# A change to a kernel

A Trainium2 kernel in Tile for eight cores. Each change is traced through the code before it is run; then its result is given, and at the end why.

## The inputs

From the reference program:

~~~python
D_MODEL = 1024
BATCH = 1
SEQ = 1024
DEPTH = 2
N_META = 16
BLOCK = 128
PAD = BLOCK - N_META
WINDOW = 128
ROPE_THETA = 10000.0
HEAD_DIM = 64
A_HEADS = 4
A_KV_HEADS = 2
A_WIDTH = A_HEADS * HEAD_DIM
B_HEADS = 4
B_QK_DIM = HEAD_DIM
B_V_DIM = 2 * HEAD_DIM
B_WIDTH = B_HEADS * B_V_DIM
C_HEADS = 4
C_DK = HEAD_DIM
C_DV = HEAD_DIM
C_WIDTH = C_HEADS * C_DV
C_CHUNK = 16
D_MIX = A_WIDTH + B_WIDTH + C_WIDTH
IN_SPLITS = (A_WIDTH, A_KV_HEADS * HEAD_DIM, A_KV_HEADS * HEAD_DIM, A_WIDTH,
             2 * B_HEADS * B_QK_DIM, 2 * B_HEADS * B_QK_DIM, B_WIDTH, B_WIDTH,
             C_HEADS * C_DK, C_WIDTH, C_HEADS * C_DK, C_HEADS * C_DK, C_WIDTH)
N_IN = sum(IN_SPLITS)
ALPHA = (2 * DEPTH) ** 0.25
BETA = (8 * DEPTH) ** -0.25
LN_EPS = 1e-5
RMS_EPS = 1e-6
NEG = -1e30
F_MIN = 1e-30
kernel_name = "hymba_style_bidir_hybrid_block"
_drawn_inputs = setup_float32
def setup_float32(seed: int = 0) -> dict:
    key = jax.random.key(0)
    ks = jax.random.split(key, 14)
    nrm = jax.random.normal
    return {
        "x": nrm(ks[0], (BATCH, SEQ, D_MODEL), jnp.float32),
        "meta": nrm(ks[1], (N_META, D_MODEL), jnp.float32),
        "emb_ln_g": 1.0 + 0.02 * nrm(ks[2], (D_MODEL,), jnp.float32),
        "emb_ln_b": 0.02 * nrm(ks[3], (D_MODEL,), jnp.float32),
        "w_in": nrm(ks[4], (DEPTH, D_MODEL, N_IN), jnp.float32) * D_MODEL ** -0.5,
        "w_out": nrm(ks[5], (DEPTH, D_MIX, D_MODEL), jnp.float32) * (D_MIX ** -0.5) * BETA,
        "a_sink": 0.5 * nrm(ks[6], (DEPTH, A_HEADS), jnp.float32),
        "b_lam": 0.1 * nrm(ks[7], (DEPTH, 4, B_QK_DIM), jnp.float32),
        "b_subln_w": 1.0 + 0.02 * nrm(ks[8], (DEPTH, B_WIDTH), jnp.float32),
        "c_lb_logits": 0.5 * nrm(ks[9], (DEPTH, C_HEADS * C_DK), jnp.float32),
        "c_norm_w": 1.0 + 0.02 * nrm(ks[10], (DEPTH, C_WIDTH), jnp.float32),
        "ln_g": 1.0 + 0.02 * nrm(ks[11], (DEPTH, D_MODEL), jnp.float32),
        "ln_b": 0.02 * nrm(ks[12], (DEPTH, D_MODEL), jnp.float32),
    }
def setup_float32(seed=0):
    import zlib
    import numpy as np
    out = dict(_drawn_inputs(seed))
    spreads = {}
    factors = {'meta': 3.306,
     'a_sink': 64.0,
     'b_subln_w': 23.769,
     'c_lb_logits': 6.551,
     'c_norm_w': 25.026}
    for name, (base, spread) in spreads.items():
        noise = np.random.default_rng([zlib.crc32(name.encode()), seed]).standard_normal(out[name].shape)
        drawn = base * np.exp(spread * noise) if base else spread * noise
        out[name] = __import__('jax').numpy.asarray(drawn.astype(out[name].dtype))
    for name, factor in factors.items():
        out[name] = (out[name] * factor).astype(out[name].dtype)
    return out
def setup_inputs():
    return {k: jnp.asarray(v).astype(jnp.bfloat16) for k, v in setup_float32(0).items()}
~~~

## The kernel

This version passes the check below. Parts that the changes do not touch are left out, as marked.

~~~python
import math
import numpy as np
import ml_dtypes
import concourse.bass as bass
from concourse import mybir
BF = mybir.dt.bfloat16
F32 = mybir.dt.float32
AF = mybir.ActivationFunctionType
ALU = mybir.AluOpType
AX = mybir.AxisListType
RG = [list(range(8))]
ET = mybir.EngineType
ORDERED = {ET.PE, ET.Activation, ET.DVE, ET.Pool, ET.SP}
D = 1024
NM = 16
# ... lines 16 to 26 left out
def _decay_sums(n):
# ... lines 28 to 30 left out
    for j in (1, 2, 3):
        out.append((u // 4 == s // 4) & (u > s) & (u % 4 <= j))
    for j in (1, 2, 3):
        out.append((u // 16 == s // 16) & (u > s) & ((u // 4) % 4 < j) & ((s // 4) % 4 < j))
    for m in (16, 32, 64):
        same = u // (2 * m) == s // (2 * m)
        second = (s // m) % 2 == 1
        out.append(same & np.where(second, (u // m % 2 == 1) & (u <= s), (u // m % 2 == 0) & (u > s)))
    return [o.astype(np.float32) for o in out]
def _constants():
# ... lines 41 to 54 left out
    swap = np.zeros((128, 128))
    swap[p ^ 32, p] = 1.0
# ... lines 57 to 69 left out
    ss = np.arange(128)[:, None]
    mi = ((ss // 4 == t // 4) & (ss <= t)).astype(np.float32)
    mm = ((ss // 16 == t // 16) & (ss // 4 < t // 4)).astype(np.float32)
    fl = lambda a: a[::-1, ::-1]
    mub = fl(((ss // 16 < t // 16)).astype(np.float32))
# ... lines 75 to 81 left out
    parts = [ident, swap, fw.reshape(128, -1), bw.reshape(128, -1), mfw.reshape(128, -1), mbw.reshape(128, -1),
             endf, endb, masks.reshape(128, -1), m16s.reshape(128, -1)]
    names = ["ident", "swap", "fw", "bw", "mfw", "mbw", "endf", "endb", "masks", "m16"]
# ... lines 85 to 118 left out
def kernel(tc, ins, outs):
    nc = tc.nc
    V, S, G, PE, SY = nc.vector, nc.scalar, nc.gpsimd, nc.tensor, nc.sync
# ... lines 122 to 127 left out
    with tc.sbuf_pool(name="const", bufs=1) as cp, tc.sbuf_pool(name="wts", bufs=1) as wp, \
            tc.sbuf_pool(name="act", bufs=1) as ap, tc.sbuf_pool(name="work", bufs=2) as kp, \
            tc.psum_pool(name="p2", bufs=2) as pp2, tc.psum_pool(name="p1", bufs=4) as pp1, \
            tc.manual_schedule(engines=ORDERED):
        def ps2(dt=F32):
            return pp2.tile([128, 1024], dt, name="ps2")
        def ps1():
            return pp1.tile([128, 512], F32, name="ps1")
# ... lines 136 to 151 left out
        S.dma_start(out=tab[:, 0:256], in_=dr["tab"][:, 0:256])
        def tb(n):
            o, w = off[n]
            return tab[:, o:o + w]
        ident = tb("ident")
# ... lines 157 to 204 left out
        class Exchange:
            def __init__(self, everies):
                self.cm = tc.collective(replica_groups=RG, shared_outs=[e[:] for e in everies], sems=len(everies))
                self.cc = self.cm.__enter__()
                self.left = list(zip(everies, self.cc.sems))
            def send(self, mine):
                every, sem = self.left.pop(0)
                inc = self.cc.remote_dma_broadcast_einops(every[:], mine[:], remote_sem=sem, repeat="R p f -> S p R f")
                self.cc.wait_inc(sem, inc, acquire=[every[:]])
                if not self.left:
                    self.cm.__exit__(None, None, None)
        every1s, every2s = [], []
        for l in range(2):
            every1s.append([ap.tile([128, 8, w], BF, name="every" + n_) for n_, w in (("K", 512), ("V", 512), ("A", 256))])
            every2s.append(ap.tile([128, 8, 260], BF, name="every2"))
        exchanges = [Exchange(every1s[0])]
        mone = cp.tile([128, 2], F32, name="mone")
        G.memset(mone[:], -1.0)
        def warm(p, n):
            for _ in range(n):
                PE.matmul(p[:, 0:512], zeros[:, 0:128], zeros[:], start=True, stop=True)
        warm(ps2(), 16)
# ... lines 227 to 257 left out
        def setup_small():
# ... lines 259 to 268 left out
        def setup_lb(step):
            if step == 0:
                V.tensor_tensor(lb1[:, 0, :], clb[:, 0, :], clb[:, 1, :], op=ALU.max)
            elif step == 1:
                for l in (1, 0):
                    G.tensor_tensor(lb1[:, l, :], clb[:, l, :], lb1[:, 0, :], op=ALU.subtract)
            elif step == 2:
                S.activation(lb1[:], lb1[:], AF.Exp)
            else:
                lbs = kp.tile([128, 256], F32, name="lbs", tag="f2", bufs=4)
                G.tensor_tensor(lbs[:], lb1[:, 0, :], lb1[:, 1, :], op=ALU.add)
                V.reciprocal(lbs[:], lbs[:])
                for l in range(2):
                    G.tensor_tensor(lb1[:, l, :], lb1[:, l, :], lbs[:], op=ALU.mult)
        def stats(src, n, tagp):
            st = kp.tile([128, 2, 6], F32, name="st" + tagp)
            for i in range(2):
                V.bn_stats(st[:n, i, :], src[:n, i * 512:(i + 1) * 512])
# ... lines 287 to 291 left out
        def layer_norm_out(dst, h):
# ... lines 293 to 297 left out
            for c in hs:
                V.scalar_tensor_tensor(dst[:, c], h[:, c], mv[:, 2:3], b[:, c], op0=ALU.mult, op1=ALU.add)
        def transpose_rows(dst, src, n, c0, k0, k1, on=None):
            p = pp1.tile([128, 8, 128], BF, name="ps1")
            for k in range(k0, k1):
                PE.transpose(p[:, k, 0:n], src[0:n, k * 128:(k + 1) * 128], ident[0:n, 0:n])
            if on is V:
                V.tensor_copy(dst[:, k0:k1, c0:c0 + n], p[:, k0:k1, 0:n])
            else:
                S.activation(dst[:, k0:k1, c0:c0 + n], p[:, k0:k1, 0:n], AF.Copy)
# ... lines 308 to 311 left out
        def norm_a(src, n, gb, tagp):
            mv = stats(src, n, tagp)
            hx = ap.tile([128, 8, n], BF, name="hT" + tagp)
            xh = kp.tile([n, D], BF, name="xh" + tagp, tag="hb" if n == 128 else "th", bufs=1)
            return dict(mv=mv, hx=hx, xh=xh, n=n, gb=gb, src=src)
        def norm_x(N):
            for i in range(2):
                c = slice(512 * i, 512 * i + 512)
                V.tensor_scalar(N["xh"][:, c], N["src"][:N["n"], c], N["mv"][:N["n"], 0:1], N["mv"][:N["n"], 2:3], op0=ALU.subtract, op1=ALU.mult)
        def norm_t(N):
            n, xh = N["n"], N["xh"]
            N["ps"] = []
            for i in range(2):
                p = pp1.tile([128, 4, 128], BF, name="ps1")
                N["ps"].append(p)
                for k in range(4):
                    PE.transpose(p[:, k, 0:n], xh[:, (4 * i + k) * 128:(4 * i + k + 1) * 128], ident[0:n, 0:n])
        def norm_e(N):
            hx, gb, ps, n = N["hx"], N["gb"], N.pop("ps"), N["n"]
# ... lines 331 to 336 left out
        def norm_rows(h, src, n, mv):
            nm = kp.tile([128, 1], F32, name="nmr")
            V.scalar_tensor_tensor(nm[:n], mv[:n, 0:1], -1.0, mv[:n, 2:3], op0=ALU.mult, op1=ALU.mult)
            S.activation(h[:n], src[:n], AF.Identity, scale=mv[:n, 2:3], bias=nm[:n])
# ... lines 341 to 347 left out
        sl = lambda a, w=128: slice(a, a + w)
        def behind(dma, ins_):
            tc.add_manual_dep(dma.ins, ins_.ins.name, sync, reason="behind the exchange")
        def proj_T(dst, W, cols, hx):
            for k in range(8):
                PE.matmul(dst, W[:, k, cols], hx[:, k, :], start=(k == 0), stop=(k == 7))
        def proj(dst, W, c0, w, hx):
            for k in range(8):
                PE.matmul(dst, hx[:, k, :], W[:, k, c0:c0 + w], start=(k == 0), stop=(k == 7))
        class Rope:
            def __init__(self, W, colss, hx, meta=False):
                n, w = len(colss), NM if meta else 128
                self.n, self.w, self.c0 = n, w, 128 if meta else 0
                tg = "m" if meta else ""
                p = ps1()
                pv = p[:, 0:n * w].rearrange("p (n t) -> p n t", n=n)
                for i, cs in enumerate(colss):
                    proj_T(pv[:, i, :], W, cs, hx)
# ... lines 366 to 375 stand in the diff
        def rms_rows(ss, n, nh, w, fac, c):
            G.tensor_scalar(ss, ss, fac / (w * c * c), 1e-6 / (c * c), op0=ALU.mult, op1=ALU.add)
            G.tensor_tensor(ss, ss, half[:n, 0:nh], op=ALU.pow)
        def layer(l, hT, W, mv, src, meta_in):
            last = l == 1
            Wk, Wc, Wq, Wg = W
            (everyK, everyV, everyA), every2 = every1s[l], every2s[l]
            cB, cC = 0.5 * (1.0 - lam_inits[l]), 0.25
            R = {}
            mineK = kp.tile([128, 512], BF, name="mineK", bufs=1)
            mineV = kp.tile([128, 512], BF, name="mineV", bufs=1)
            mineA = kp.tile([128, 256], BF, name="mineA", bufs=1)
            kmeta = kp.tile([128, 5, NM], BF, name="kmeta", bufs=1)
            vmeta = kp.tile([NM, 640], BF, name="vmeta", bufs=1)
            qTm = kp.tile([128, 6, NM], BF, name="qTm", bufs=1)
            qc = kp.tile([128, 2, TT], BF, name="qc", bufs=1)
            gt = kp.tile([128, D], BF, name="gt", bufs=1)
            gtm = kp.tile([NM, D], BF, name="gtm", bufs=1)
# ... lines 394 to 398 left out
            def put_k(i0):
                def put(t1, t2, n):
                    R["k"] = V.tensor_tensor(mk4[:, i0:i0 + n, :], t1[:, 0:n, :], t2[:, 0:n, :], op=ALU.add)
                return put
            def put_q(i0):
                def put(t1, t2, n):
# ... lines 405 to 407 left out
                return put
            def gates(n, hx, nd, tagp):
                w = 256 * nd
                pz = ps2()
# ... lines 412 to 415 left out
                if tagp == "o" and l:
                    S.preload_act_table_set("natural_log_exp_and_others")
# ... lines 418 to 433 left out
                else:
# ... lines 435 to 438 left out
                    for d in range(nd):
                        cs = slice(d * 256, d * 256 + 256)
                        G.tensor_tensor(kk[:n, cs], a[:n, cs], lb1[:n, 0, :], op=ALU.mult)
                        V.tensor_tensor(b[:n, cs], b[:n, cs], lb1[:n, 0, :], op=ALU.mult)
                        V.tensor_tensor(b[:n, cs], b[:n, cs], lb1[:n, 1, :], op=ALU.add)
# ... lines 444 to 452 left out
                pe = ps1()
                PE.matmul(pe[:n, 0:256], tb("endf")[0:n, 0:n], lf[:n, 0:256], start=True, stop=True)
                if nd == 2:
                    PE.matmul(pe[:n, 256:512], tb("endb")[0:n, 0:n], lf[:n, 256:512], start=True, stop=True)
# ... lines 457 to 461 left out
                pu = ps1()
                if tagp == "o":
# ... lines 464 to 466 left out
                    pl = ps1()
# ... lines 468 to 475 left out
                        V.tensor_copy(m2v[64 * q:64 * q + 64], puv[64 * q:64 * q + 64, :, 64 * q:64 * q + 64])
                    exchanges.pop().send(mine2)
                else:
                    for t in range(2):
                        PE.matmul(pu[:, t * 128:(t + 1) * 128], kh[:NM, t * 128:(t + 1) * 128], ic[:NM, t * 128:(t + 1) * 128], start=True, stop=True)
                    yield
                    um = R["um"] = kp.tile([128, 2, 64], BF, name="um", bufs=1)
                    puv = pu[:, 0:256].rearrange("p (t v) -> p t v", t=2)
                    for q in range(2):
                        V.tensor_copy(um[64 * q:64 * q + 64], puv[64 * q:64 * q + 64, :, 64 * q:64 * q + 64])
            def meta_values():
                p, p2 = ps1(), ps1()
                proj(p[:NM, :], Wk, 512, 512, R["hTm"])
                proj(p2[:NM, 0:128], Wk, 1152, 128, R["hTm"])
                S.activation(vmeta[:, 0:512], p[:NM, :], AF.Copy)
                S.activation(vmeta[:, 512:640], p2[:NM, 0:128], AF.Copy)
# ... lines 492 to 498 stand in the diff
                    G.tensor_copy(qmbd[r].rearrange("p (h x) -> p h x", h=4)[:, :, c * 16:c * 16 + 16], qTm[r, 0:4, :])
                    G.tensor_copy(qam[r, 2 * c:2 * c + 2, :], qTm[r, 4:6, :])
            def c_queries(hx, c0, w):
                pq = ps1()
                pqv = pq[:, 0:2 * w].rearrange("p (n t) -> p n t", n=2)
                for i in range(2):
                    proj_T(pqv[:, i, :], Wc, sl(i * 128), hx)
                th = kp.tile([128, D], BF, name="th", bufs=1)
                thq = th[:, 0:2 * w].rearrange("p (n t) -> p n t", n=2)
                S.activation(thq, pqv, AF.Tanh, scale=0.5)
                V.scalar_tensor_tensor(qc[:, :, c0:c0 + w], thq, 1.0, pqv, op0=ALU.add, op1=ALU.mult)
            def gates_proj(hx, n):
                p = R["gp", n] = ps2()
                for i in range(2):
                    proj(p[:n, i * 512:(i + 1) * 512], Wg, i * 512, 512, hx)
            def gates_tanh(g, n):
                p = R.pop(("gp", n))
                th = kp.tile([128, D], BF, name="th", bufs=1)
                for i in range(2):
                    cs = sl(i * 512, 512)
                    S.activation(th[:n, cs], p[:n, cs], AF.Tanh, scale=0.5)
                    V.scalar_tensor_tensor(g[:n, cs], th[:n, cs], 1.0, p[:n, cs], op0=ALU.add, op1=ALU.mult)
# ... lines 521 to 525 left out
            def b_meta_scores():
                pme = ps1()
                for i in range(8):
                    PE.matmul(pme[:, i * 16:i * 16 + 16], qz[:, i // 2, i % 2, :], kmeta[:, i // 2, :], start=True, stop=True)
                sme = R["sme"] = kp.tile([128, 8, NM], F32, name="sme", bufs=1)
                S.activation(sme[:].rearrange("p a b -> p (a b)"), pme[:, 0:128], AF.Copy)
                mxm = R["mxm"] = kp.tile([128, 8], F32, name="mxm", bufs=1)
                V.tensor_reduce(mxm[:], sme[:], axis=AX.X, op=ALU.max)
            def b_s(i):
                hh, c = i // 2, i % 2
                p = R["p", i] = ps2()
# ... lines 537 to 543 left out
            def b_exp(i):
                hh, c = i // 2, i % 2
                p, nb = R.pop(("p", i)), R.pop(("nb", i))
# ... lines 547 to 560 left out
            def b_t(hh):
                P, zz = R["P", hh]
                dg = R.pop(("dg", hh))
                po = R["po", hh] = ps1()
                pts = R["pT", hh] = [ps1(), ps1()]
                for g in range(2):
                    for k in range(4):
                        o, b = pts[g][:, k * 128:(k + 1) * 128], sl((4 * g + k) * 128)
                        PE.matmul(o, P[:, 0, b], ident, start=True, stop=False)
                        PE.matmul(o, P[:, 1, b], dg[:], start=False, stop=True)
                PE.matmul(po[:NM, 128:256], P[:, 0, 1024:1040], ident, start=True, stop=False)
                PE.matmul(po[:NM, 128:256], P[:, 1, 1024:1040], dg[:], start=False, stop=True)
            def b_te(hh, g):
# ... lines 574 to 580 left out
                else:
                    V.tensor_copy(av, pts[g][:])
                    V.tensor_copy(aT[:NM, 8, :], R["po", hh][:NM, 128:256])
            def b_av(hh):
                aT, po = R.pop(("aT", hh)), R["po", hh]
                R["zz", hh] = R.pop(("P", hh))[1]
                for k in range(8):
                    PE.matmul(po[:, 0:128], aT[:, k, :], everyV[:, k, hh * 128:hh * 128 + 128], start=(k == 0), stop=False)
                PE.matmul(po[:, 0:128], aT[:NM, 8, :], vBm[:, hh, :], start=False, stop=True)
            def b_sq(hh):
                po, zz = R["po", hh], R["zz", hh]
                sq = kp.tile([128, 128], BF, name="sq")
                S.activation(sq[:], po[:, 0:128], AF.Square, scale=zz[:, 6:7], accum_out=ss4[:, hh:hh + 1])
                S.activation(ob[:, hh, :], R.pop(("po", hh))[:, 0:128], AF.Copy)
# ... lines 595 to 601 left out
            def a_s(kv):
                p = R["pa", kv] = ps2()
# ... lines 604 to 616 left out
            def a_exp(kv):
                p, za = R.pop(("pa", kv)), R["za", kv]
# ... lines 619 to 627 left out
            def a_t(kv):
                PA = R.pop(("PA", kv))
                pT = pp1.tile([128, 8, 128], BF, name="ps1")
# ... lines 631 to 637 left out
            def a_av(kv):
                aT, za = R.pop(("aTa", kv)), R.pop(("za", kv))
                po = ps1()
                for j in range(2):
                    o = po[:, j * 64:j * 64 + 64]
# ... lines 643 to 645 left out
                for j in range(2):
                    cs = sl((2 * kv + j) * 64, 64)
                    V.scalar_tensor_tensor(y[:, cs], po[:, j * 64:j * 64 + 64], za[:, 3, j:j + 1], gt[:, cs], op0=ALU.mult, op1=ALU.mult)
            NT = T if last else TT
            def c_keys():
                kT = R["kT"] = kp.tile([128, 4, TT], BF, name="kT", bufs=1)
                R["EX"] = kp.tile([128, 4, NV, TT], BF, name="EX", bufs=1)
                pk = pp1.tile([128, 4, 256], BF, name="ps1")
                for t in range(4):
                    PE.transpose(pk[:, t, 0:128], R["kko"][:, t * 128:(t + 1) * 128], ident)
                    if not last:
                        PE.transpose(pk[:, t, 128:TT], R["kkm"][:NM, t * 128:(t + 1) * 128], ident[:NM, :NM])
                S.activation(kT[:, :, 0:NT], pk[:, :, 0:NT], AF.Copy)
            def c_sums(t):
                kT, EX, lf = R["kT"], R["EX"], R["lfo"]
                d = t // 2
                Tm = tb("fw" if d == 0 else "bw")
                ls = lf[:, t * 128:(t + 1) * 128]
                for v0, nv in ((0, 4), (4, 4), (8, 3)):
                    pa = ps1()
                    PE.matmul(pa[:, 0:nv * 128], ls, Tm[:, v0 * 128:(v0 + nv) * 128], start=True, stop=True)
                    if v0 == 8 and not last:
                        PE.matmul(pa[:, 384:512], R["lfm"][:NM, t * 128:(t + 1) * 128], tb("mfw" if d == 0 else "mbw")[:NM, :], start=True, stop=True)
                    S.activation(EX[:, t, v0:v0 + nv, 0:128], pa[:, 0:nv * 128].rearrange("p (v s) -> p v s", v=nv), AF.Exp)
                    if v0 == 8 and not last:
                        S.activation(EX[:, t, 0:8, 128:TT], pa[:, 384:512].rearrange("p (v s) -> p v s", v=8), AF.Exp)
            def c_scale(t, E1, E2):
                kT, EX = R["kT"], R["EX"]
                d = t // 2
                E1.tensor_tensor(EX[:, t, 2:8, 0:NT], EX[:, t, 2:8, 0:NT], kT[:, t:t + 1, 0:NT].broadcast_to([128, 6, NT]), op=ALU.mult)
                qv = qc[:, t % 2:t % 2 + 1, 0:NT]
                V.tensor_tensor(EX[:, t, 0:2, 0:NT], EX[:, t, 0:2, 0:NT], qv.broadcast_to([128, 2, NT]), op=ALU.mult)
                if t % 2:
                    for li, m in enumerate((16, 32, 64)):
                        for half_, f in ((1 - d, qc[:, :, 0:128]), (d, kT[:, t - 1:t + 1, 0:128])):
                            for b in range(64 // m):
                                lo = 2 * m * b + m * half_
                                e = EX[:, t - 1:t + 1, V_L + li, lo:lo + m]
                                E2.tensor_tensor(e, e, f[:, :, lo:lo + m], op=ALU.mult)
# ... lines 685 to 702 left out
            mkv = tb("masks").rearrange("p (m s) -> p m s", m=5)
            def c_scores():
                AT = R["AT"] = kp.tile([128, 3, 2, 4, 128], BF, name="AT", bufs=1)
                psi, psm = ps2(), ps2()
                siv = psi[:].rearrange("p (a t s) -> p a t s", a=2, t=4)
                smv = psm[:].rearrange("p (a t s) -> p a t s", a=2, t=4)
                small_scores(siv, smv, 0, 128)
                for i, sv in ((0, siv), (1, smv)):
                    for par in range(2):
                        V.tensor_tensor(AT[:, i, par].rearrange("p (d x) s -> p d x s", d=2), sv[:, par].rearrange("p (d x) s -> p d x s", d=2),
                                        mkv[:, 2 * i:2 * i + 2, :].unsqueeze(2).broadcast_to([128, 2, 2, 128]), op=ALU.mult)
            def c_upper():
                AT, EX = R["AT"], R["EX"]
                for par in range(2):
                    psu = ps1()
# ... lines 718 to 720 left out
                    for t in range(4):
                        d = t // 2
                        for li, m in enumerate((64, 32, 16)):
# ... lines 724 to 734 left out
            def c_meta_scores():
                psc = ps2()
# ... lines 737 to 739 left out
                V.tensor_tensor(ATm[:].rearrange("p a i t s -> p a (i t s)"), psc[:NM].rearrange("p (a x) -> p a x", a=2)[:, :, 0:128],
                                tb("m16")[:NM].unsqueeze(1).broadcast_to([NM, 2, 128]), op=ALU.mult)
            def c_weights():
# ... lines 743 to 749 left out
                for i, sh in enumerate((1, 2, 4)):
# ... lines 751 to 767 left out
            def c_products():
                WFe, WBe, um = R["WFe"], R["WBe"], R["um"]
                UA = every2[:, :, 0:256].rearrange("p r (t v) -> p r t v", t=4)
                XX = kp.tile([128, 17, 2, 64], BF, name="XX", tag="AT", bufs=1)
                Xf, Xb = R["Xf"], R["Xb"] = XX[:, 0:9], XX[:, 9:17]
                bc = lambda w, n: w.unsqueeze(3).broadcast_to([128, n, 2, 64])
                G.tensor_tensor(Xf[:, 0], um[:], WFe[:, 0, :].unsqueeze(2).broadcast_to([128, 2, 64]), op=ALU.mult)
                G.tensor_tensor(Xf[:, 1:9], UA[:, :, 0:2, :], bc(WFe[:, 1:9, :], 8), op=ALU.mult)
                G.tensor_tensor(Xb, UA[:, :, 2:4, :], bc(WBe[:, 0], 8), op=ALU.mult)
                if not last:
                    Xm = R["Xm"] = kp.tile([128, 8, 2, 64], BF, name="Xm", tag="aT", bufs=3)
                    G.tensor_tensor(Xm[:], UA[:, :, 2:4, :], bc(WBe[:, 1], 8), op=ALU.mult)
            def c_states():
                pst = ps1()
                sets = [("Xf", 9), ("Xb", 8)] + ([] if last else [("Xm", 8)])
                for i, (nm, n) in enumerate(sets):
                    X = R.pop(nm)
                    for j in range(n):
                        PE.matmul(pst[:, i * 128:i * 128 + 128], ident, X[:, j].rearrange("p t v -> p (t v)"), start=(j == 0), stop=(j == n - 1))
                nst = 2 * len(sets)
# ... lines 788 to 799 stand in the diff
            def c_values():
                AT, EX, ic = R["AT"], R["EX"], R["ico"]
                py = R["py"] = ps1()
                for pr in range(2):
                    o = py[:, pr * 128:(pr + 1) * 128]
                    PE.matmul(o, EX[:, pr, V_QF, 0:128], Sbd[:, pr, :], start=True, stop=False, skip_group_check=True)
                    PE.matmul(o, EX[:, 2 + pr, V_QF, 0:128], Sbd[:, 2 + pr, :], start=False, stop=False, skip_group_check=True)
                    for par in range(2):
                        hd = 2 * pr + par
                        oh = py[:, hd * 64:(hd + 1) * 64]
                        for t in (pr, 2 + pr):
                            for i in range(3):
                                PE.matmul(oh, AT[:, i, par, t, :], ic[:, hd * 64:(hd + 1) * 64], start=False, stop=(i == 2 and t > 1), skip_group_check=True)
            ym = kp.tile([NM, D], BF, name="ym", tag="hmb", bufs=1)
            def mb_s():
                p, pb = R["mp"] = ps2(), ps1()
# ... lines 816 to 821 left out
            def mb_sm():
                p, pb = R.pop("mp")
# ... lines 824 to 837 left out
            def mb_t():
                P, wsum = R.pop("mP"), R["wsum"]
                pT, pm = ps1(), ps1()
# ... lines 841 to 846 left out
            def mb_av():
                aT = R.pop("maT")
                pom = R["pom"] = ps1()
                for hh in range(4):
                    o = pom[:NM, hh * 128:(hh + 1) * 128]
                    for k in range(8):
                        PE.matmul(o, aT[:, k, hh * 16:hh * 16 + 16], everyV[:, k, hh * 128:hh * 128 + 128], start=(k == 0), stop=False)
                    PE.matmul(o, aT[:NM, 8, hh * 16:hh * 16 + 16], vBm[:, hh, :], start=False, stop=True)
            def mb_o():
                pom = R.pop("pom")
# ... lines 857 to 861 left out
                for hh in range(4):
                    cs = slice(256 + hh * 128, 384 + hh * 128)
                    V.scalar_tensor_tensor(ym[:, cs], pom[:NM, hh * 128:(hh + 1) * 128], ssm[:, hh:hh + 1], gtm[:, cs], op0=ALU.mult, op1=ALU.mult)
            def ma_s():
                pa = R["mpa"] = ps1()
# ... lines 867 to 870 left out
            def ma_sm():
                pa = R.pop("mpa")
# ... lines 873 to 884 left out
            def ma_t():
                Pa, dga = R.pop("mPa"), R.pop("dga")
                pt = ps1()
# ... lines 888 to 892 left out
            def ma_av():
                aTa = R.pop("maTa")
                pov = ps1()
                for hh in range(4):
                    kv = hh // 2
                    o = pov[:NM, hh * 64:(hh + 1) * 64]
                    PE.matmul(o, aTa[:, 0, hh * 16:hh * 16 + 16], everyA[:, 0, 128 + kv * 64:192 + kv * 64], start=True, stop=False)
                    PE.matmul(o, aTa[:NM, 1, hh * 16:hh * 16 + 16], vAm[:, kv, :], start=False, stop=True)
                V.tensor_tensor(ym[:, 0:256], pov[:NM, 0:256], gtm[:, 0:256], op=ALU.mult)
            def meta_c():
                EX, ATm, icm = R["EX"], R["ATm"], R["icm"]
                pym = R["pym"] = ps1()
                for pr in range(2):
                    o = pym[:NM, pr * 128:(pr + 1) * 128]
                    PE.matmul(o, EX[:, 2 + pr, V_QF, 128:TT], Sbd[:, 4 + pr, :], start=True, stop=False, skip_group_check=True)
                    for par in range(2):
                        hd = 2 * pr + par
                        oh = pym[:NM, hd * 64:(hd + 1) * 64]
                        for t in (pr, 2 + pr):
# ... lines 912 to 918 stand in the diff
                    PE.matmul(pom[:NM, :], yT[:, k, 128:TT], R["Wo"][:, k, i * 512:(i + 1) * 512], start=(k == 0), stop=(k == 7))
                return pom
            def meta_res(i, pom):
                V.scalar_tensor_tensor(hm[:, i * 512:(i + 1) * 512], hm[:, i * 512:(i + 1) * 512], ALPHA, pom[:NM, :], op0=ALU.mult, op1=ALU.add)
            k0 = Rope(Wk, [sl(0), sl(128)], hT)
            k1 = Rope(Wk, [sl(256), sl(384)], hT)
            k0.finish(put_k(0))
            k1.finish(put_k(2))
            ex = exchanges.pop()
            ex.send(mineK)
            p, p2 = ps1(), ps1()
            proj(p[:], Wk, 512, 512, hT)
            S.activation(mineV[:], p[:], AF.Copy)
            ex.send(mineV)
            kA = Rope(Wk, [sl(1024)], hT)
            proj(p2[:, 0:128], Wk, 1152, 128, hT)
            S.activation(mineA[:, 128:256], p2[:, 0:128], AF.Copy)
            kA.finish(lambda t1, t2, n: V.tensor_tensor(mineA[:, 0:128], t1[:, 0, :], t2[:, 0, :], op=ALU.add))
            ex.send(mineA)
            exchanges.append(Exchange([every2]))
# ... lines 939 to 948 stand in the diff
            def load_band():
                for b, r0 in ((0, (pid + 7) % 8), (2, (pid + 1) % 8)):
                    SY.dma_start(out=kbd[:, b, :], in_=everyA[:, bass.ds(r0, 1), 0:128].squeeze(1))
                    SY.dma_start(out=vbd[:, b, :], in_=everyA[:, bass.ds(r0, 1), 128:256].squeeze(1))
            def load_wo():
                Wo = R["Wo"] = wp.tile([128, 8, D], BF, name="Wo", tag="Wg")
                wv = ins["w_out"][l].rearrange("(k p) n -> p k n", p=128)
                for i in range(2):
                    SY.dma_start(out=Wo[:, :, i * 512:(i + 1) * 512], in_=wv[:, :, i * 512:(i + 1) * 512])
            def meta_keys(fin):
                if not fin:
                    R["mk"] = Rope(Wk, [sl(0), sl(128), sl(256), sl(384), sl(1024)], hTm, True)
                else:
# ... lines 962 to 972 stand in the diff
                        V.scalar_tensor_tensor(h[:, cs], h[:, cs], ALPHA, po[:], op0=ALU.mult, op1=ALU.add)
            go = gates(128, hT, 2, "o")
            gm = gates(NM, hTm, 1 if last else 2, "m")
            def adv(*gs):
                for g in gs:
                    next(g, None)
            def a_zt(kv):
                a_z(kv)
                a_t(kv)
            def scores(i):
                if i < 8:
                    b_s(i)
                elif i < 10:
                    a_s(i - 8)
            def attention(hooks):
                scores(0)
                on = lambda n: n if 0 <= n < 4 else None
                for i in range(12):
                    hh, odd = i // 2, i % 2
                    scores(i + 1)
                    if odd and on(hh - 2) is not None:
                        b_av(hh - 2)
                    if i < 8:
                        b_max(i)
                    elif i < 10:
                        a_max(i - 8)
                    if odd and on(hh - 1) is not None:
                        b_dg(hh - 1)
                        b_t(hh - 1)
                    if i < 8:
                        b_exp(i)
                    elif i < 10:
                        a_exp(i - 8)
                    if odd:
                        if on(hh - 2) is not None:
                            b_sq(hh - 2)
                    else:
                        if on(hh - 1) is not None:
                            b_z(hh - 1)
                        if on(hh - 2) is not None:
                            b_te(hh - 2, 0)
                            b_te(hh - 2, 1)
                    for f in hooks.get(i, ()):
                        f()
                b_norm()
            if not last:
# ... lines 1019 to 1023 left out
                Wg = load_wg(0)
                SY.dma_start(out=tab[:, 256:ends], in_=dr["tab"][:, 256:ends])
                SY.dma_start(out=tab[:, ends + 256:], in_=dr["tab"][:, ends + 256:])
                load_meta_small()
                norm_t(hTm_norm)
                norm_e(hTm_norm)
                wq = ps2()
                warm(wq, 6)
                q0 = Rope(Wq, [sl(0), sl(128), sl(256)], hT)
                q1 = Rope(Wq, [sl(384), sl(512), sl(640)], hT)
                meta_keys(False)
                norm_rows(h, src, 128, mv)
                q0.finish(put_q(0))
                meta_keys(True)
                q1.finish(put_q(3))
                b_meta_scores()
# ... lines 1040 to 1046 stand in the diff
                gain_rows(hm, NM, lng_in)
                adv(gm)
                gates_proj(hT, 128)
                adv(go, go, go)
                adv(gm)
                ma_s()
                mb_s()
                adv(go, go)
                setup_lb(1)
                adv(gm, gm, gm)
                adv(gm, gm)
                mb_sm()
                ma_sm()
                mb_z()
                c_keys()
                c_sums(0)
                mb_t()
                ma_t()
                c_weights()
                S.preload_act_table_set("exp_and_others")
                gates_tanh(gt, 128)
                c_weights_exp()
                c_queries(hT, 0, 128)
                c_queries(hTm, 128, NM)
                Wc_n = load_wc(1)
                c_sums(1)
                c_products()
# ... lines 1074 to 1100 stand in the diff
                adv(go)
                adv(go)
                q0.finish(put_q(0))
                q1.finish(put_q(3))
                adv(go)
                adv(go)
                norm_t(hTm_norm)
                norm_e(hTm_norm)
                meta_keys(False)
                adv(gm)
# ... lines 1111 to 1161 stand in the diff
                exchanges.pop().send(hb2)
                allo = R["allo"]
                SY.dma_start(out=out[0].rearrange("(r p) d -> p r d", p=128), in_=allo[:])
            else:
                R_prev["lng"] = load_ln(ins["ln_g"][0:1], ins["ln_b"][0:1])
# ... lines 1167 to 1176 stand in the diff
                    meta_res(1, pm[1])
                    Nm = norm_a(hm, NM, gb, "m")
                    norm_x(Nm)
                    return Nm
                layer(1, N["hx"], [Wk_n, Wc_n, Wq_n, None], N["mv"], h, meta_end)
        R_prev = {}
        lngs = []
        N0 = norm_a(xt, 128, gb, "o")
        norm_x(N0)
        norm_t(N0)
        norm_e(N0)
        Nm0 = norm_a(mt, NM, gb, "m")
        norm_x(Nm0)
        layer(0, N0["hx"], [Wk, None, Wq, None], N0["mv"], xt, Nm0)
~~~

## The check

Each version is built for the chip and then run in the instruction-level simulator with its race detector on. The run must end, and the outputs must be finite and agree with the reference within bounds. A version can fail by a data race, a semaphore race, a deadlock, NaN or inf, wrong values, a read of memory that it has not written, or a refusal by the build. The simulator fills memory that was never written with NaN and refuses most reads of bytes that still belong to an earlier tile. Tile gives a tile its slot at its first write; tiles of one tag take their slots in the order in which the code first writes them, while other ready work may be reordered; a deadlock over slots is found when the kernel is built.

## Change 1, to the kernel above

~~~diff
--- before.py
+++ after.py
@@ -366,10 +366,15 @@
                 self.xs, self.t1, self.t2 = [kp.tile([128, 6 if meta else 3, w], BF, name=nm + tg) for nm in ("ropex", "ropet", "ropeu")]
                 S.activation(self.xs[:, 0:n, :], pv, AF.Copy)
             def finish(self, put):
+                self.swap()
+                self.join(put)
+            def swap(self):
+                n, w = self.n, self.w
+                self.p2 = ps1()
+                PE.matmul(self.p2[:, 0:n * w], tb("swap"), self.xs[:, 0:n, :].rearrange("p n t -> p (n t)"), start=True, stop=True)
+            def join(self, put):
                 n, w, c0, xs, t1, t2 = self.n, self.w, self.c0, self.xs, self.t1, self.t2
-                p2 = ps1()
-                p2v = p2[:, 0:n * w].rearrange("p (n t) -> p n t", n=n)
-                PE.matmul(p2[:, 0:n * w], tb("swap"), xs[:, 0:n, :].rearrange("p n t -> p (n t)"), start=True, stop=True)
+                p2v = self.p2[:, 0:n * w].rearrange("p (n t) -> p n t", n=n)
                 V.tensor_tensor(t2[:, 0:n, :], xs[:, 0:n, :], rope[:, 0:1, c0:c0 + w].broadcast_to([128, n, w]), op=ALU.mult)
                 V.tensor_tensor(t1[:, 0:n, :], p2v, rope[:, 1:2, c0:c0 + w].broadcast_to([128, n, w]), op=ALU.mult)
                 put(t1, t2, n)
@@ -492,7 +497,7 @@
             def meta_queries():
                 R["mq6"] = Rope(Wq, [sl(128 * i) for i in range(6)], R["hTm"], True)
             def meta_queries_end():
-                R.pop("mq6").finish(
+                R.pop("mq6").join(
                     lambda t1, t2, n: V.tensor_tensor(qTm[:], t1[:], t2[:], op=ALU.add))
                 for c in range(2):
                     r = slice(64 * c, 64 * c + 64)
@@ -788,12 +793,17 @@
                 pstv = pst[:, 0:nst * 64].rearrange("p (t v) -> p t v", v=64)
                 V.tensor_copy(Sbd[0:64, 0:nst, 0:64], pstv[0:64])
                 S.activation(Sbd[64:128, 0:nst, 64:128], pstv[64:128], AF.Copy)
-            def c_out(dst, src, gate, n, tagp):
+            def c_out(*a):
+                c_out_sums(*a)
+                c_out_rows(*a)
+            def c_out_sums(dst, src, gate, n, tagp):
                 sq = kp.tile([128, 4, 64], F32, name="f2t", tag="f2", bufs=4)
                 S.activation(sq[:n].rearrange("p h v -> p (h v)"), src, AF.Square)
-                ss = kp.tile([128, 4], F32, name="ssc" + tagp, bufs=1)
+                ss = R["ssc", tagp] = kp.tile([128, 4], F32, name="ssc" + tagp, bufs=1)
                 V.tensor_reduce(ss[:n], sq[:n], axis=AX.X, op=ALU.add)
                 rms_rows(ss[:n], n, 4, 64, 0.25, cC)
+            def c_out_rows(dst, src, gate, n, tagp):
+                ss = R["ssc", tagp]
                 for i in range(4):
                     V.scalar_tensor_tensor(dst[:, i * 64:(i + 1) * 64], src[:, i * 64:(i + 1) * 64], ss[:n, i:i + 1],
                                            gate[:, i * 64:(i + 1) * 64], op0=ALU.mult, op1=ALU.mult)
@@ -912,7 +922,8 @@
                             for i in range(2):
                                 PE.matmul(oh, ATm[:, par, i, t, :], icm[:NM, hd * 64:(hd + 1) * 64], start=False, stop=(i == 1 and t > 1), skip_group_check=True)
             def meta_c_out():
-                c_out(ym[:, 768:1024], R.pop("pym")[:NM, 0:256], gtm[:, 768:1024], NM, "m")
+                R["cm"] = ym[:, 768:1024], R.pop("pym")[:NM, 0:256], gtm[:, 768:1024], NM, "m"
+                c_out_sums(*R["cm"])
             def meta_proj(i):
                 pom = ps1()
                 for k in range(8):
@@ -939,10 +950,10 @@
             kbd = R["kbd"] = kp.tile([128, 3, 128], BF, name="kbd", bufs=1)
             vbd = R["vbd"] = kp.tile([128, 3, 128], BF, name="vbd", bufs=1)
             sk8 = R["sk8"] = kp.tile([128, 4], F32, name="sk8", bufs=1)
+            hTm_norm = meta_in() if last else meta_in
             if last:
                 q0 = Rope(Wq, [sl(0), sl(128), sl(256)], hT)
                 q1 = Rope(Wq, [sl(384), sl(512), sl(640)], hT)
-            hTm_norm = meta_in() if last else meta_in
             hTm = R["hTm"] = hTm_norm["hx"]
             sent = G.tensor_copy(kbd[:, 1, :], mineA[:, 0:128])
             G.tensor_copy(vbd[:, 1, :], mineA[:, 128:256])
@@ -962,11 +973,11 @@
                     R.pop("mk").finish(lambda t1, t2, n: V.tensor_tensor(kmeta[:], t1[:, 0:5, :], t2[:, 0:5, :], op=ALU.add))
             def sinks():
                 G.tensor_scalar(sk8[:], sinkt[:, 4 * l:4 * l + 4], 8.0, None, op0=ALU.mult)
-            def project_out(part):
-                if not part:
+            def project_out(part, *halves):
+                if "out" not in R:
                     R["out"] = [ps1(), ps1()]
-                for i, po in enumerate(R["out"]):
-                    cs = sl(i * 512, 512)
+                for i in halves:
+                    po, cs = R["out"][i], sl(i * 512, 512)
                     for k in (range(6, 8) if part else range(6)):
                         PE.matmul(po[:], yT[:, k, 0:128], R["Wo"][:, k, cs], start=(k == 0), stop=(k == 7))
                     if part:
@@ -1040,7 +1051,7 @@
                 norm_rows(hm, mt, NM, hTm_norm["mv"])
                 lng_in = load_ln(ins["emb_ln_g"].unsqueeze(0), ins["emb_ln_b"].unsqueeze(0))
                 S.preload_act_table_set("natural_log_exp_and_others")
-                attention({0: [meta_values, setup_small], 2: [lambda: setup_lb(0)], 3: [meta_queries], 5: [meta_queries_end], 6: [sinks], 9: [lambda: adv(go)],
+                attention({0: [meta_values, setup_small], 1: [meta_queries], 2: [lambda: setup_lb(0), lambda: R["mq6"].swap()], 3: [meta_queries_end], 6: [sinks], 9: [lambda: adv(go)],
                            10: [lambda: adv(go), lambda: a_zt(0)], 11: [lambda: adv(gm), lambda: adv(go), lambda: a_zt(1)]})
                 Wk_n, Wq_n = load_wk(1), load_wq(1)
                 gain_rows(h, 128, lng_in)
@@ -1074,27 +1085,30 @@
                 a_av(0)
                 a_av(1)
                 c_scale(0, V, V)
+                c_sums(2)
+                c_scale(1, V, V)
+                c_sums(3)
+                mb_av()
                 gates_proj(hTm, NM)
-                c_sums(2)
-                mb_av()
-                c_scale(1, V, V)
+                c_scale(2, V, V)
                 b_gate(0)
                 b_gate(1)
+                ma_av()
+                exchanges.append(Exchange(every1s[1]))
+                c_scale(3, V, V)
                 gates_tanh(gtm, NM)
                 setup_lb(2)
                 load_wo()
-                ma_av()
-                exchanges.append(Exchange(every1s[1]))
-                c_sums(3)
-                c_scale(2, V, V)
                 c_states()
                 transpose_rows(yT, y, 128, 0, 0, 6)
+                c_scores()
                 mb_o()
-                c_scale(3, V, V)
-                c_scores()
                 c_upper()
                 c_meta_scores()
-                project_out(0)
+                project_out(0, 0)
+                c_values()
+                meta_c()
+                project_out(0, 1)
                 setup_lb(3)
             else:
                 Wg = load_wg(1)
@@ -1111,51 +1125,51 @@
                 adv(gm)
                 adv(go)
                 meta_keys(True)
+                b_meta_scores()
                 adv(go)
-                b_meta_scores()
+                meta_values()
                 adv(gm)
                 adv(gm)
                 norm_rows(h, src, 128, mv)
                 gain_rows(h, 128, R_prev["lng"])
                 load_band()
-                attention({0: [lambda: adv(go, go), lambda: adv(gm, gm)], 1: [lambda: adv(go, go), meta_values],
-                           6: [sinks], 9: [lambda: S.preload_act_table_set("exp_and_others"), c_weights], 10: [lambda: a_zt(0)], 11: [lambda: a_zt(1)]})
+                attention({0: [lambda: adv(go), lambda: adv(gm)], 1: [lambda: adv(go), lambda: adv(gm)], 2: [lambda: adv(go)], 3: [lambda: adv(go)],
+                           6: [sinks], 7: [lambda: S.preload_act_table_set("exp_and_others")],
+                           9: [c_weights], 10: [lambda: a_zt(0)], 11: [lambda: a_zt(1)]})
                 R["allo"] = wp.tile([128, 8, D], BF, name="allo", tag="Wk")
                 exchanges.append(Exchange([R["allo"]]))
                 c_weights_exp()
+                adv(gm, gm)
                 c_queries(hT, 0, 128)
                 c_keys()
                 c_sums(0)
                 adv(gm, gm)
+                c_sums(1)
+                c_scale(0, V, V)
                 gates_proj(hT, 128)
-                c_scale(0, V, V)
-                adv(gm)
-                c_sums(1)
-                adv(gm)
+                c_products()
                 c_scale(1, V, V)
+                c_sums(2)
                 gates_tanh(gt, 128)
                 load_wo()
                 lngs.append(load_ln(ins["ln_g"][1:2], ins["ln_b"][1:2]))
-                c_products()
-                c_sums(2)
+                c_sums(3)
+                c_scale(2, V, V)
                 a_av(0)
                 a_av(1)
                 b_gate(0)
                 b_gate(1)
-                c_scale(2, V, V)
-                c_sums(3)
+                c_scale(3, V, V)
                 c_states()
                 transpose_rows(yT, y, 128, 0, 0, 6)
-                c_scale(3, V, V)
                 c_scores()
                 c_upper()
-                project_out(0)
-            c_values()
-            if not last:
-                meta_c()
+                project_out(0, 0)
+                c_values()
+                project_out(0, 1)
             c_out(y[:, 768:1024], R["py"][:, 0:256], gt[:, 768:1024], 128, "c")
             transpose_rows(yT, y, 128, 0, 6, 8)
-            project_out(1)
+            project_out(1, 0, 1)
             if last:
                 hb2 = kp.tile([128, D], BF, name="hbn", tag="hb", bufs=1)
                 layer_norm_out(hb2, h)
@@ -1167,10 +1181,12 @@
                 gb = gb_columns(load_gb(ins["ln_g"][0], ins["ln_b"][0]))
                 N = norm_a(h, 128, gb, "o")
                 norm_x(N)
+                meta_c_out()
+                warm(ps2(), 8)
                 norm_t(N)
                 norm_e(N)
+                c_out_rows(*R["cm"])
                 def meta_end():
-                    meta_c_out()
                     transpose_rows(yT, ym, NM, 128, 0, 8)
                     pm = [meta_proj(0), meta_proj(1)]
                     meta_res(0, pm[0])
~~~

### Trace

1. The diff, hunk by hunk.
 - `Rope.finish` is split into `swap` (one `ps1` tile, the matmul) and `join` (the DVE part).
 - `meta_queries_end` calls `join` instead of `finish`.
 - `c_out` is split into `c_out_sums` and `c_out_rows`, with `R["ssc", tagp]` between them.
 - `meta_c_out` does the sums only and stores `R["cm"]`.
 - In the last layer `meta_in()` moves behind `q0` and `q1`.
 - `project_out` takes halves; the `ps1` pair is created once, under `"out" not in R`.
 - Layer 0 attention hooks: `meta_queries` at 1, `swap` at 2, `meta_queries_end` at 3.
 - Layer 0 tail: `c_sums`, `c_scale`, `gates_proj`, `ma_av`, `gates_tanh(gtm, NM)`, `c_values` and `meta_c` are reordered.
 - Layer 1: `go`, `gm`, `c_products` and the sums are reordered, and `meta_values` moves before attention.
 - Layer end: `meta_c_out`, a warm-up in `ps2`, and later `c_out_rows(*R["cm"])`.

2. Rope split. Does anybody call `join` without `swap`? `mq6` is created at hook 1, `R["mq6"].swap()` runs at hook 2, and `R.pop("mq6").join` runs at hook 3. All other users call `finish`, which does both. The matmul writes columns 0 to 95 (6 tiles of 16), and `p2v` reads the same 96.

 Slots: `ps1` has 4. At i=3 the held tile is `self.p2`, and `b_t(0)` first writes `pts[0]`, `pts[1]` and `po`, which makes 4. The hook at the end of i=3 then reads `p2`. No fifth tile is demanded before that read, so the count fits exactly.

3. `c_out` split. For "c", the wrapper `c_out(*a)` runs sums then rows in the old order. For "m", `R["cm"]` holds `pym`, which stays in its slot until `c_out_rows` after `norm_e(N)`. Between them `norm_t(N)` takes two `ps1` tiles, so three are held. `warm` uses `ps2`. `ssc` is written by the DVE reduce and by `rms_rows` before `c_out_rows` reads it. `c_out_rows(*R["cm"])` stands ahead of the call `layer(1, ...)`, so layer 0's `gtm` is still current there. It closes.

4. `project_out` halves, layer 0. First writes in order: `out[0]` at `project_out(0, 0)`, `py` in `c_values`, `pym` in `meta_c`, `out[1]` at `project_out(0, 1)`. That is 4 of 4. The next `ps1` is the one in `transpose_rows(yT, y, 128, 0, 6, 8)`; `c_out` reads `py` for the last time before it, so a slot returns. `project_out(1, 0, 1)` runs k = 6, 7 for both halves, with stop at 7. Half 0 starts at k=0 in its own bank and half 1 in another, so no `first_mm` meets the other group's bits. It closes.

5. Moved `meta_in()`, last layer. `q0` and `q1` each hold one `ps1` only until their ScalarE copy into `xs`. `meta_end` then takes one transpose tile and two `meta_proj` tiles. `ym` columns 768 to 1023 were filled by `c_out_rows` before `layer(1)`. It closes.

6. Layer 0 tail, C group. `c_sums(0)` to `c_sums(3)` each precede their `c_scale(t)`. `c_scale(1)` touches EX tiles 0 and 1, `c_scale(3)` tiles 2 and 3, and both pairs are filled by then. `c_scores` takes two `ps2` tiles; the gates tile of `gates_proj(hTm, NM)` has been read by `gates_tanh` ahead of it. `c_meta_scores` precedes `meta_c`, which reads `ATm`. `c_states` precedes `c_values`, so `Sbd` is written.

7. Layer 0 tail, gates for the meta rows. Who writes `gtm` before its first read? The tile is made by `gtm = kp.tile([NM, D], BF, name="gtm", bufs=1)`. The printed writer is `gates_tanh(gtm, NM)`, whose last printed line puts `(th+1)*p` into `g[:n, cs]` for both halves, columns 0 to 511 and 512 to 1023. The printed readers are `mb_o`, `c_out_rows` on `R["cm"]`, and `ma_av`, whose last line is `V.tensor_tensor(ym[:, 0:256], pov[:NM, 0:256], gtm[:, 0:256], op=ALU.mult)`.

 Old order: `gates_tanh(gtm, NM)`, `setup_lb(2)`, `load_wo()`, `ma_av()`. The write came first.

 New order: `mb_av()`, `gates_proj(hTm, NM)`, `c_scale(2, V, V)`, `b_gate(0)`, `b_gate(1)`, `ma_av()`, the `Exchange`, `c_scale(3, V, V)`, then `gates_tanh(gtm, NM)`. The read now comes first.

 Both instructions are on VectorE, and `manual_schedule(engines=ORDERED)` lists DVE, so code order is kept. The Trainium skill's page on PSUM states that the VectorE queue is strict FIFO, so the multiply cannot slip behind the later write either. `gates_proj` before `ma_av` fills only its PSUM tile, not `gtm`. This is layer 0, so no earlier layer's `gtm` exists either; with one buffer the tile has no slot until the `gates_tanh` that follows. The suspicion stands: 16 rows by 256 columns are multiplied by bytes nobody has written.

8. Other readers of `gtm`. `mb_o()` comes after `gates_tanh` in the new order, and so does `c_out_rows`. Only `ma_av` is ahead.

9. Layer 1 generators. Layer 0 completes `go` within 8 advances (hooks 9, 10, 11, then 3, then 2). Layer 1 now gives 6 before attention and one at each of i = 0 to 3, so it ends by i=1, before `b_t(0)` at i=3 holds three `ps1` tiles. Later `next(g, None)` calls do nothing. `gm` gets 4 before attention, 2 in it and 4 after, against 8 in layer 0, so `R["um"]` is there before `c_products`.

10. Layer 1 remaining moves. `meta_values` writes `vmeta` before attention and frees its two `ps1` tiles at once. `project_out(0, 0)`, `c_values`, `project_out(0, 1)` hold three tiles. Nothing fails here.

11. Weighing. The slot counts in steps 2 and 4 fit at exactly four, and no printed line makes a cycle of waits. Step 7 is certain on every schedule: in layer 0 `ma_av` reads `gtm[:, 0:256]` before `gates_tanh(gtm, NM)` has written it. The expected outcome is a refusal as a read of unwritten memory. A NaN further on would be only the follow-up of the same read, and a complaint from the builder about the missing slot is the less likely form.

Verdict before the run: it reads memory that it has not written, or goes out of bounds (chance of passing: 4 in 100).

### Result

The version read memory that it had not written, or went out of bounds.

~~~text
concourse.bass_interp.WorkerFailure: Worker process crashed during simulation: 1 (exit code 1), 2 (exit code 1), 3 (exit code 1), 4 (exit code 1), 5 (exit code 1), 6 (exit code 1), 7 (exit code 1), 8 (exit code 1)
Worker 1 raised RuntimeError: Attempt to read data for sbuf tensor gtm_248 (id: 60) accessed memory that's uninitialized
(The other workers' errors are in this exception's `raised`, and on stderr.)
~~~

## Trying a fix

Step 7 found it: `gtm_248` is layer 0's `gtm`, read by `ma_av()` ahead of `gates_tanh(gtm, NM)`. The writer moves up, and `ma_av` stays ahead of `Exchange(every1s[1])`, whose `everyA` shares the one-buffer name with the tile `ma_av` reads.

~~~diff
--- before.py
+++ after.py
@@ -1094,8 +1094,8 @@
                 b_gate(0)
                 b_gate(1)
+                gates_tanh(gtm, NM)
                 ma_av()
                 exchanges.append(Exchange(every1s[1]))
                 c_scale(3, V, V)
-                gates_tanh(gtm, NM)
                 setup_lb(2)
                 load_wo()
~~~

`gates_proj(hTm, NM)` has filled its `ps2` tile by then, so `gates_tanh` can write all of `gtm` before `ma_av`, `mb_o` and `c_out_rows` read it. No tile is added, and `ma_av` still precedes the new `Exchange`. The remaining risk is a second fault in the other moves, above all the `ps1` count of exactly four around `project_out(0, 1)` and in attention. That weighs less than the evidence for the repair. Chance of passing: 80 in 100.

The patched version passed the check.

The run confirms that writing `gtm` before `ma_av` is enough for the check, though the patched version was not run on a chip. The patch cures the fault. It gives up one detail of the change: `ma_av()`, the `Exchange` and `c_scale(3, V, V)` no longer stand ahead of `gates_tanh(gtm, NM)`. Moving `ma_av()` and the `Exchange` together behind `gates_tanh(gtm, NM)` would also put the write first.

## Why change 1 failed

The deciding rule, that never-written memory may as a rule not be read, comes from the check's description; the order comes from the code. In the kernel before the change, the multiply was protected because `gates_tanh(gtm, NM)` stood before `ma_av()`.

On a chip (not run) the multiply would take whatever bytes lay in that place, and columns 0 to 255 of `ym`, which `meta_end` transposes and projects into `hm`, would be wrong. The dataflow in the code settles that harm.

The trace in hindsight. Step 7 decided it, and the result confirms its read before write. Step 1 is false where it says that `meta_in()` moves behind `q0` and `q1`: the diff puts the call ahead of them, and step 5, which takes up `q0` and `q1` first, follows that wrong order. Step 9 counts the printed advances correctly, but its "ends by i=1" is not proven: it assumes that layer 1's generator needs no more advances than layer 0's. Layer 0 prints 1+1+1+3+2 = 8 in its hooks and tail; layer 1 prints six before attention and four more in hooks 0 to 3, so where the generator ends rests on left-out lines of `gates`. The slot counts in steps 2 and 4 also lean on left-out lines. The patched version's pass shows that none of these points made the check fail; it does not prove the counts themselves.

To carry over. When calls are reordered in a hand-scheduled layer, list for each single-buffered tile its writer and every reader, and check that the writer's call still stands before the first reader's.
